# A change to a kernel

A Trainium2 kernel in raw Bass. Each change is traced through the code before it is run; then its result is given, and at the end why.

## The inputs

From the reference program:

~~~python
D_MODEL = 1024
BATCH = 1
SEQ = 256
DEPTH = 2
GRID_W = 64
CTX_LEN = 256
HEAD_DIM = 64
MIX_HEADS = D_MODEL // HEAD_DIM
A_Q_HEADS = MIX_HEADS // 2
A_KV_HEADS = A_Q_HEADS // 4
B_Q_HEADS = MIX_HEADS - A_Q_HEADS
B_KV_HEADS = B_Q_HEADS // 4
WINDOW = 128
BLOCK = 128
NA_ROWS = 8
NA_COLS = 16
NA_QCOLS = 16
NA_KCOLS = NA_QCOLS + NA_COLS
C_HEADS = D_MODEL // (2 * HEAD_DIM)
C_V_DIM = 2 * HEAD_DIM
D_FF = 4 * D_MODEL
ROPE_THETA = 10000.0
EPS = 1e-6
A_QW = A_Q_HEADS * HEAD_DIM
A_KVW = A_KV_HEADS * HEAD_DIM
B_QW = B_Q_HEADS * HEAD_DIM
B_KVW = B_KV_HEADS * HEAD_DIM
EVEN_WIDTHS = (A_QW, A_KVW, A_KVW, B_QW, B_KVW, B_KVW)
EVEN_IN = A_QW + 2 * A_KVW + B_QW + 2 * B_KVW
EVEN_OUT = A_QW + B_QW
C_QKW = C_HEADS * 2 * HEAD_DIM
C_VW = C_HEADS * C_V_DIM
ODD_IN = 2 * C_QKW + C_VW
A_HEADS = 6
A_NOPE = 64
A_ROPE = 32
A_V = 64
Q_LORA = 768
KV_LORA = 256
B_HEADS = 6
DILATED_PATTERNS = ((128, 1), (512, 4), (2048, 16))
C_HEADS_2 = 4
IDX_HEADS = 8
IDX_DIM = 64
def setup_inputs(seed=0):
    out = dict(first_inputs(seed))
    for name, value in second_inputs(seed + 1).items():
        if name != "x":
            out[name + "_2"] = value
    return out
def setup_inputs(seed=0):
    import zlib
    import numpy as np
    out = dict(_drawn_inputs(seed))
    spreads = {}
    factors = {'norm1_g': 5.11,
     'a_sink': 8.0,
     'b_rpb': 8.0,
     'lam_q1': 8.0,
     'lam_k1': 3.142,
     'lam_q2': 3.138,
     'subln_g': 6.192,
     'b_ada_2': 5.642,
     'q_norm_g_2': 8.0,
     'kv_norm_g_2': 8.0}
    for name, (base, spread) in spreads.items():
        noise = np.random.default_rng([zlib.crc32(name.encode()), seed]).standard_normal(out[name].shape)
        drawn = base * np.exp(spread * noise) if base else spread * noise
        out[name] = jnp.asarray(drawn.astype(out[name].dtype))
    for name, factor in factors.items():
        out[name] = (out[name] * factor).astype(out[name].dtype)
    return out
~~~

## The kernel

This version passes the check below. Parts that the changes do not touch are left out, as marked.

~~~python
import math
from contextlib import ExitStack
import concourse.bass as bass
import numpy as np
from concourse import mybir
F32 = mybir.dt.float32
F32R = mybir.dt.float32r
ALU = mybir.AluOpType
ACT = mybir.ActivationFunctionType
AX = mybir.AxisListType
P = 128
D = 1024
KT = D // P
# ... lines 14 to 17 left out
ADA_SLOTS = 4
# ... lines 19 to 29 left out
C_WIN, C_NBR, C_CAU = 1536, 2048, 2560
C_END = 2944
P_CV, P_AB, P_N1, P_N2, P_FIN, P_LNG, P_LNB, P_QN, P_KVN, P_SUB, P_SINK, P_LAM = (
# ... lines 33 to 37 left out
U_L0_MLP = U_L0_OUT + KT
MLP_UNITS = QUARTERS * 16
U_L1 = U_L0_MLP + MLP_UNITS
L1_FM = 16
U_L1_OUT = U_L1 + L1_FM + 8
U_L1_MLP = U_L1_OUT + KT
U_B2 = U_L1_MLP + MLP_UNITS
B2_FM1 = 9
B2_FM2 = 14
B2_UNITS = B2_FM1 + B2_FM2 + 6 + KT + 6 + 1 + 1 + KT
UNITS = U_B2 + 2 * B2_UNITS
FIRST = 5
NARROW = 3
ADA_GROUPS = FIRST + 8
ADA_UNITS = ADA_GROUPS * KT
def ada_width(g):
    return 256 if isinstance(g, int) and g < NARROW else ADA_N
def program(nc, wall, aall, const, prm, xin, rpb, ali, out):
    with ExitStack() as top:
        def sb(name, shape, dt=F32, scope=top):
            return scope.enter_context(nc.sbuf_tensor(name, shape, dt))
        sems = {}
        def sem(name):
            if name not in sems:
                sems[name] = top.enter_context(nc.semaphore(name))
            return sems[name]
        ps = top.enter_context(nc.psum_tensor("ps", [P, 8, 512], F32))
# ... lines 65 to 67 left out
        wlo = sb("wlo", [P, SLOTS, 1024], F32R)
        wk1 = sb("wk1", [P, 4, 512])
        wk2 = sb("wk2", [P, 4, 512])
        RS = sb("RS", [P, 512])
# ... lines 72 to 78 stand in the diff
        nsink = sb("nsink", [P, 8])
        mhalf = sb("mhalf", [P, 1])
        ident = cst[:, C_ID:C_ID + P]
        ones = cst[:, C_ONE:C_ONE + P]
# ... lines 83 to 96 left out
        aring = sb("aring", [P, ADA_SLOTS, GROUP], F32, b1)
# ... lines 98 to 122 left out
        GT = sb("GT", [P, KT, N], F32, b2)
# ... lines 124 to 128 left out
        AL = sb("AL", [P, 10, 384], F32, b2)
        MO = sb("MO", [P, 2, P], F32, b2)
# ... lines 131 to 137 left out
        KOFF, KLEN = (0, P), (P, 2 * P)
        class Norm:
            def __init__(self, src, n, T, width, streams, dst, eps=1e-6, keep=None, ready=None,
                         direct=False):
                self.src, self.n, self.T, self.width, self.eps = src, n, T, width, eps
                self.streams = streams
                self.dst = dst
                self.keep = keep
# ... lines 146 to 152 stand in the diff
            return lambda k: SC[:, scale_row, k:k + 1], lambda k: adacol(s, v, t0 + k)
        Hd = (lambda k: Hh[:, k, :], lambda k: Hl[:, k, :])
        Hdx = (lambda k: Hh[:, k, 0:N], lambda k: Hl[:, k, 0:N])
        Gd = (lambda k: Gh[:, k, :], lambda k: Gl[:, k, :])
        def counted(name, base):
            return lambda k: [(name, base + k + 1)]
        norms = {}
        norms["l0a"] = Norm(xt, 8, 512, D, [(0, *mod(0, 0, 0, 0)), (N, *mod(1, 0, 1, 0))], Hd,
                            ready=lambda k: [("x_landed", 16)])
        norms["l0b"] = Norm(xt, 8, 512, D, [(0, *mod(2, 0, 0, 24)), (N, *mod(3, 0, 1, 24))], Hd,
                            ready=counted("out_added", 0))
        norms["l1a"] = Norm(xt, 8, 512, D, [(0, *mod(4, 1, 0, 0)), (N, *mod(5, 1, 1, 0))], Hd,
                            ready=counted("mlp_added", 25))
        norms["l1b"] = Norm(xt, 8, 256, D, [(0, *mod(6, 1, 0, 24))], Hdx, ready=counted("out_added", 8))
        norms["fin"] = Norm(xt, 8, 256, D, [(0, *mod(8, 2, 2, 0))], Gd, ready=counted("mlp_added", 57),
                            keep=(lambda k: X[:, k, 0:N], lambda k: par[:, P_FIN + k:P_FIN + k + 1], None))
        for l in range(2):
            norms[f"q{l}"] = Norm(lambda k, T: PQ[:, k, 0:T], 6, 256, 768,
                                  [(0, lambda k, l=l: par[:, P_QN + 6 * l + k:P_QN + 6 * l + k + 1], None)],
                                  (lambda k: CQh[:, k, :], lambda k: CQl[:, k, :]),
                                  ready=lambda k: [])
            norms[f"kv{l}"] = Norm(lambda k, T: PQ[:, 6 + k, 0:T], 2, 256, 256,
                                   [(0, lambda k, l=l: par[:, P_KVN + 2 * l + k:P_KVN + 2 * l + k + 1], None)],
                                   (lambda k: CQh[:, 6 + k, :], lambda k: CQl[:, 6 + k, :]),
                                   ready=lambda k: [], direct=True)
            norms[f"ln{l}"] = Norm(xt, 8, 256, D, [(0, *mod(9, 2, 2, 24))] if l == 0 else [],
                                   Gd if l == 0 else None, eps=1e-5, ready=counted("centred", 8 * l), direct=True,
                                   keep=(lambda k: X[:, k, 0:N],
                                         lambda k, l=l: par[:, P_LNG + 8 * l + k:P_LNG + 8 * l + k + 1],
                                         lambda k, l=l: par[:, P_LNB + 8 * l + k:P_LNB + 8 * l + k + 1]))
        order = ["l0a", "l0b", "l1a", "l1b", "fin", "q0", "kv0", "ln0", "q1", "kv1", "ln1"]
        tiles = split_tiles = 0
        for idx, name in enumerate(order):
            n = norms[name]
            n.t0, n.h0, n.idx = tiles, split_tiles, idx
            tiles += n.n
            split_tiles += n.n if n.dst else 0
        class Tile:
            def __init__(self, T, rope, dst, rest=()):
                self.T, self.rope = T, rope
                self.dst = dst if isinstance(dst, list) else [(slice(0, dst.shape[0]), dst)]
                self.rest = rest
        class Proj:
            outs = 0
            ropes = 0
            def __init__(self, u0, tiles):
# ... lines 199 to 201 left out
                Proj.ropes += sum(t.rope is not None for t in tiles)
            def rope_index(self, i):
                return self.r0 + sum(t.rope is not None for t in self.tiles[:i])
# ... lines 205 to 230 left out
        for l in range(2):
            u = U_B2 + l * B2_UNITS
# ... lines 233 to 245 left out
        class Job:
            def __init__(self, q, k, nk, bias, pre, post, v, dst, sink=None, diff=False, gate=None):
                self.q, self.k, self.nk, self.bias, self.pre, self.post = q, k, nk, bias, pre, post
                self.v, self.dst, self.sink, self.diff, self.gate = v, dst, sink, diff, gate
# ... lines 250 to 252 left out
        for kind in range(2):
            for i in range(4):
                for t in range(4):
                    ctx_q = t >= 2
                    t2 = t % 2
                    bias = None
                    if not ctx_q:
                        bias = (two(cst[:, C_WIN + N * t2:C_WIN + N * t2 + N], N) if kind == 0
                                else BI[:, t2, 2 * i:2 * i + 2, :])
                    k0 = N if ctx_q else 0
                    jobs.append(Job(
                        q=[Q0[:, 4 * kind + i, P * t:P * t + P] for r in range(2)],
                        k=[K0[:, kind, r, k0:2 * N] for r in range(2)],
                        nk=2 * N - k0, bias=bias, pre=1.0, post=0.125,
                        v=(lambda kt, r, kind=kind, k0=k0: V0[:, k0 // P + kt, P * kind + 64 * r:P * kind + 64 * r + 64]),
                        dst=(Hh[:, 4 * kind + i, P * t:P * t + P], Hl[:, 4 * kind + i, P * t:P * t + P]),
                        sink=(2 * i if kind == 0 else None)))
        J_L0 = (0, len(jobs))
        for h in range(8):
            for t in range(2):
                jobs.append(Job(
                    q=[Q1[:, h, r, P * t:P * t + P] for r in range(2)],
                    k=[K1[:, h, :] for r in range(2)], nk=2 * N, bias=None, pre=1.0, post=0.125,
                    v=(lambda kt, r, h=h: V1[:, kt, P * h:P * h + P]),
                    dst=(Hh[:, h, P * t:P * t + P], Hl[:, h, P * t:P * t + P]), diff=True))
        J_L1 = (J_L0[1], len(jobs))
        J_B2 = []
        for l in range(2):
            j0 = len(jobs)
            for i in range(3):
                for t in range(2):
                    jobs.append(Job(
                        q=[QA[0:96, 2 * i + r, P * t:P * t + P] for r in range(2)],
                        k=[KA[0:96, 2 * i + r, 0:KLEN[t]] for r in range(2)], nk=KLEN[t],
                        bias=two(cst[:, C_CAU + KOFF[t]:C_CAU + KOFF[t] + KLEN[t]], KLEN[t]),
                        pre=96 ** -0.5, post=1.0,
                        v=(lambda kt, r, i=i: VA[:, kt, 64 * (2 * i + r):64 * (2 * i + r) + 64]),
                        dst=(Gh[:, i, P * t:P * t + P], Gl[:, i, P * t:P * t + P]), gate=GT[:, i, P * t:P * t + P]))
            for i in range(3):
                for t in range(2):
                    jobs.append(Job(
                        q=[QZ[:, i, r, P * t:P * t + P] for r in range(2)],
                        k=[KQ[:, i, 0:KLEN[t]] for r in range(2)], nk=KLEN[t],
                        bias=AL[:, 2 * i:2 * i + 2, KOFF[t]:KOFF[t] + KLEN[t]], pre=0.125, post=1.0,
                        v=(lambda kt, r, i=i: V2[:, kt, N + 64 * (2 * i + r):N + 64 * (2 * i + r) + 64]),
                        dst=(Gh[:, 3 + i, P * t:P * t + P], Gl[:, 3 + i, P * t:P * t + P]),
                        gate=GT[:, 3 + i, P * t:P * t + P]))
            for i in range(2):
                for t in range(2):
                    jobs.append(Job(
                        q=[QZ[:, 3 + i, r, P * t:P * t + P] for r in range(2)],
                        k=[KQ[:, 3 + i, 0:KLEN[t]] for r in range(2)], nk=KLEN[t],
                        bias=AL[:, 6 + 2 * i:8 + 2 * i, KOFF[t]:KOFF[t] + KLEN[t]], pre=0.125, post=1.0,
                        v=(lambda kt, r, i=i: V2[:, kt, 640 * (1 - i) + 64 * r:640 * (1 - i) + 64 * r + 64]),
                        dst=(Gh[:, 6 + i, P * t:P * t + P], Gl[:, 6 + i, P * t:P * t + P]),
                        gate=GT[:, 6 + i, P * t:P * t + P]))
            J_B2.append((j0, len(jobs)))
        GJOB = {g: n for n, g in enumerate(g for g in range(len(jobs)) if jobs[g].gate is not None)}
# ... lines 311 to 314 left out
        for l in range(2):
            norms[f"q{l}"].ready = lambda k, l=l: [("proj_out", p_a[l].o0 + 9), ("rope_out", p_a[l].r0 + 1)]
        @block.sync
        def _(sp):
            def weight(u, slot):
                if not isinstance(u, int) or u >= SLOTS:
                    sp.wait_ge(sem("w_lo"), u - (SLOTS - 1))
                src = wall[u] if isinstance(u, int) else wall[bass.ds(u, 1), :, :].rearrange("a p n -> p (a n)")
                sp.dma_start(raw[:, slot, :], src).then_inc(sem(f"w_landed{slot}"), 16)
            def ada_unit(a, slot):
                if not isinstance(a, int) or a >= ADA_SLOTS:
                    sp.wait_ge(sem("a_used"), a - (ADA_SLOTS - 1))
# ... lines 327 to 338 stand in the diff
                ada_unit(a, a)
            sp.dma_start(X[:, :, :], xin).then_inc(sem("x_landed"), 16)
            for a in range(ADA_SLOTS, 2 * KT):
                ada_unit(a, a % ADA_SLOTS)
            for u in range(SLOTS):
                weight(u, u)
            sp.dma_start(cst[:, C_COS:], const[:, C_COS:]).then_inc(sem("tables_landed"), 16)
            for u in range(SLOTS, U_L0_MLP):
                weight(u, u % SLOTS)
                i = u - SLOTS
                if i < 12:
                    for a in range(2 * KT + 2 * i, 2 * KT + 2 * i + 2):
                        ada_unit(a, a % ADA_SLOTS)
                if i == 2:
                    for qr in range(4):
                        sp.dma_start(BI[64 * (qr % 2):64 * (qr % 2) + 64, qr // 2, :, :],
                                     rpb[:, :, 64 * (3 - qr):64 * (3 - qr) + N]).then_inc(sem("rpb_landed"), 16)
# ... lines 356 to 370 stand in the diff
        @block.scalar
        def _(act):
            def split_hi(u, slot, lap):
                act.wait_ge(sem(f"w_landed{slot}"), 16 * lap)
                if not isinstance(u, int) or u >= SLOTS:
# ... lines 376 to 381 left out
            def ada_rows(g):
                act.wait_ge(sem("a_used"), 8 * g + 8)
                if not isinstance(g, int) or g:
                    act.wait_ge(sem("ada_tr"), g)
                n = ada_width(g)
                act.activation(AR[:, 0:n], ps[:, 6, 0:n], ACT.Copy).then_inc(sem("ar_ready"), 1)
            def square(n, k):
                for name, value in n.ready(k):
                    act.wait_ge(sem(name), value)
                t = n.t0 + k
                if t >= 4:
                    act.wait_ge(sem("sq_used"), t - 3)
                act.activation(SQ[:, t % 4, 0:n.T], n.src(k, n.T), ACT.Square).then_inc(sem("sq"), 1)
# ... lines 395 to 397 left out
            def his(n):
                for k in range(n.n):
                    act.wait_ge(sem("modded"), n.t0 + k + 1)
                    for c0, _, shift in n.streams:
                        c1 = min(c0 + N, n.T)
                        o, m = n.dst[0](k)[:, c0:c1], M[:, (n.t0 + k) % 2, c0:c1]
                        if n.keep or shift is None:
                            ins = act.activation(o, m, ACT.Copy)
                        else:
                            ins = act.activation(o, m, ACT.Identity, bias=shift(k))
                    ins.then_inc(sem("nhi"), 1)
            def evac(pr, i):
# ... lines 410 to 412 left out
                if t.rope is None:
                    for p, dst in t.dst:
                        ins = act.activation(dst, bank[p, 0:t.T], ACT.Copy)
# ... lines 416 to 420 left out
                    act.wait_ge(sem("rope_out"), r - 1)
                ins = act.activation(wk1[0:n, r % 2, 0:N], bank[0:n, 0:N], ACT.Copy)
                for p, dst in t.rest:
                    ins = act.activation(dst, bank[p, N:2 * N], ACT.Copy)
                ins.then_inc(sem("proj_out"), 1)
            def evac_v(u, o0, dsts):
                act.wait_ge(sem("w_used"), u + 1)
                for t, dst in enumerate(dsts):
                    act.activation(dst, ps[:, (o0 + t) % 4, 0:dst.shape[1]], ACT.Copy).then_inc(sem("proj_out"), 1)
            def attend(j0, j1):
                for s in range(j0, j1 + (6 if jobs[j0].diff else 4)):
                    if j0 <= s - 6 < j1 and jobs[s - 6].diff:
                        g = s - 6
                        act.wait_ge(sem("sub_tr"), g - j0 + 1)
                        act.activation(jobs[g].dst[0], ps[:, 5, 0:P], ACT.Identity, scale=SC[:, 12, 0:1])\
# ... lines 436 to 443 left out
                    if j0 <= s - 4 < j1:
# ... lines 445 to 456 left out
                        elif j.gate is None:
                            act.wait_ge(sem("pv_done"), g + 1)
                            act.activation(j.dst[0], ps[:, 6 + g % 2, 0:P], ACT.Copy).then_inc(sem("o_hi"), 1)
                        else:
                            act.wait_ge(sem("o_m"), GJOB[g] + 1)
                            act.activation(j.dst[0], MO[:, g % 2, :], ACT.Copy).then_inc(sem("o_hi"), 1)
                    if s < j1:
# ... lines 464 to 468 left out
                        if j.sink is not None:
                            act.activation(st[:, 8:10], st[:, 8:10], ACT.Exp)
                        for r in range(2):
                            ins = act.activation(E[:, s % 2, r, 0:j.nk], ps[:, 2 * (s % 2) + r, 0:j.nk], ACT.Exp,
# ... lines 473 to 479 stand in the diff
                        split_hi(16 * it + v, v % SLOTS, 4 * it + (v // SLOTS + 1))
                        if j < 8:
                            act.wait_ge(sem("w_used"), 16 * it + (u0 + j + 1))
                            act.wait_ge(sem("hid"), 8 * it + (h0 + j + 1))
                            act.activation(Y[:, j % 2, 0:T], ps[:, HID_BANKS[j % 4], 0:T], ACT.Relu).then_inc(sem("hid_r"), 1)
                            act.wait_ge(sem("hid_r"), 8 * it + (h0 + j + 1))
# ... lines 486 to 494 stand in the diff
            def out_proj(u0, n):
                for i in range(KT):
                    ahead(u0 + i)
# ... lines 498 to 501 left out
            act.activation(stp[:, 0, :, :], par[:, P_CV:P_CV + 24].rearrange("p (k v) -> p k v", v=3), ACT.Exp,
# ... lines 503 to 506 left out
            ada_rows(0)
            ada_rows(1)
# ... lines 509 to 511 left out
            for i in range(L0_FM):
                ahead(U_L0 + i)
                evac(p_l0, i)
                if i == 3:
                    ada_rows(2)
                if i == 7:
                    ada_rows(3)
            for h in range(2):
                ahead(U_L0 + L0_FM + h)
            evac_v(U_L0 + L0_FM + 1, V_L0, [V0[:, t, :] for t in range(4)])
            ada_rows(4)
# ... lines 523 to 529 stand in the diff
                evac(p_l1, i)
            for c in range(4):
                u = U_L1 + L1_FM + 2 * c
                ahead(u)
                ahead(u + 1)
                evac_v(u + 1, V_L1 + 4 * c, [V1[:, t, N * c:N * c + N] for t in range(4)])
# ... lines 536 to 542 stand in the diff
                for i in range(B2_FM1):
                    ahead(u0 + i)
                    evac(p_a[l], i)
                act.wait_ge(sem("rope_out"), p_a[l].r0 + 1)
# ... lines 547 to 552 left out
                squares(norms[f"kv{l}"])
# ... lines 554 to 560 left out
                his(norms[f"kv{l}"])
# ... lines 562 to 564 left out
                for c in range(3):
# ... lines 566 to 569 left out
                    if c == 0:
                        act.wait_ge(sem("nlo"), norms[f"kv{l}"].h0 + 2)
# ... lines 572 to 602 left out
        def _(dve):
# ... lines 604 to 608 left out
            def split_lo(u, slot):
                dve.wait_ge(sem("w_hi"), u + 1)
                dve.tensor_tensor(wlo[:, slot, :], raw[:, slot, :], whi[:, slot, :].bitcast(F32), ALU.subtract)\
                   .then_inc(sem("w_lo"), 1)
# ... lines 613 to 635 stand in the diff
                    link(dve.scalar_tensor_tensor(SC[:, row, :], src, 1.0, par[:, gain:gain + 8], ALU.add, ALU.mult))
            def variance(n):
                dve.wait_ge(sem("sq_used"), n.t0 + n.n)
                tt = n.T // P
                dve.tensor_scalar(VR[:, 0, 0:tt], ps[:, 7, 0:2 * tt:2], 1.0 / n.width, n.eps, ALU.mult, ALU.add)\
                   .then_inc(sem("var"), 1)
            def modulate(n):
                root = ps[:, 7, :]
                def lo(k):
                    dve.wait_ge(sem("nhi"), n.h0 + k + 1)
                    m = M[:, (n.t0 + k) % 2, :]
                    for c0, _, shift in n.streams:
                        c1 = min(c0 + N, n.T)
                        h, o = n.dst[0](k)[:, c0:c1].bitcast(F32), n.dst[1](k)[:, c0:c1]
                        if n.keep or shift is None:
# ... lines 651 to 654 left out
                dve.wait_ge(sem("spread"), n.idx + 1)
                for k in range(n.n):
                    t = n.t0 + k
                    if n.dst and n.h0 + k > 1:
                        dve.wait_ge(sem("nlo"), n.h0 + max(k - 1, 0))
                    src = n.src(k, n.T)
                    if n.keep:
                        x, g, b = n.keep[0](k), n.keep[1](k), n.keep[2]
                        ins = dve.scalar_tensor_tensor(x, src, g, root[:, 0:n.T], ALU.mult, ALU.mult)
                        if b is not None:
# ... lines 665 to 670 left out
                    else:
                        for c0, scale, _ in n.streams:
                            c1 = min(c0 + N, n.T)
                            ins = dve.scalar_tensor_tensor(M[:, t % 2, c0:c1], src[:, c0:c1], scale(k), root[:, c0:c1],
                                                           ALU.mult, ALU.mult)
                    ins.then_inc(sem("modded"), 1)
                    if n.dst and k:
                        lo(k - 1)
                if n.dst:
                    lo(n.n - 1)
            def rope(pr, i):
# ... lines 682 to 686 left out
                    dve.wait_ge(sem("rope_out"), r - 1)
                link(dve.tensor_tensor(wk1[0:n, 2 + r % 2, 0:N], wk1[0:n, r % 2, 0:N], cst[0:n, c:c + N], ALU.mult))
                link(dve.tensor_tensor(wk1[0:n, r % 2, 0:N], ps[0:n, 4 + r % 2, 0:N], cst[0:n, s:s + N], ALU.mult))
                for p, dst in t.dst:
                    ins = dve.tensor_tensor(dst, wk1[p, 2 + r % 2, 0:N], wk1[p, r % 2, 0:N], ALU.add)
                ins.then_inc(sem("rope_out"), 1)
# ... lines 693 to 699 left out
            def attend(j0, j1):
                for s in range(j0, j1 + (6 if jobs[j0].diff else 5)):
                    if j0 <= s - 6 < j1 and jobs[s - 6].diff:
                        g = s - 6
                        dve.wait_ge(sem("sub_hi"), g - j0 + 1)
                        dve.scalar_tensor_tensor(jobs[g].dst[1], ps[:, 5, 0:P], SC[:, 12, 0:1],
                                                 jobs[g].dst[0].bitcast(F32), ALU.mult, ALU.subtract)\
                           .then_inc(sem("sub_lo"), 1)
                    if j0 <= s - 5 < j1:
                        g = s - 5
                        j = jobs[g]
                        if not j.diff:
                            dve.wait_ge(sem("o_hi"), HL[g])
                            src = MO[:, g % 2, :] if j.gate is not None else ps[:, 6 + g % 2, 0:P]
                            dve.tensor_tensor(j.dst[1], src, j.dst[0].bitcast(F32), ALU.subtract)\
                               .then_inc(sem("o_lo"), 1)
                    if j0 <= s - 4 < j1 and jobs[s - 4].gate is not None:
# ... lines 717 to 722 left out
                    if s < j1:
# ... lines 724 to 727 left out
                        if j.bias is not None:
                            nb = j.bias.shape[2]
                            w = ps[:, b0:b0 + 2, 0:nb]
                            if j.pre == 1.0:
                                link(dve.tensor_tensor(w, w, j.bias, ALU.add))
                            else:
                                link(dve.scalar_tensor_tensor(w, w, j.pre, j.bias, ALU.mult, ALU.add))
                        link(dve.tensor_reduce(st[:, 0:2], ps[:, b0:b0 + 2, 0:j.nk], AX.X, ALU.max))
                        if j.sink is None:
# ... lines 737 to 743 left out
                    if j0 <= s - 1 < j1:
# ... lines 745 to 748 left out
                        if j.sink is not None:
# ... lines 750 to 796 left out
            def gated(s, t0, T):
                def add(i, bank):
                    for v in range(T // N):
                        x = X[:, i, N * v:N * v + N]
                        ins = dve.scalar_tensor_tensor(x, bank[:, N * v:N * v + N], adacol(s, v, t0 + i), x,
# ... lines 802 to 808 stand in the diff
                        dve.tensor_tensor(HIDl[:, j, 0:T], M[:, j % 2, 0:T], HIDh[:, j, 0:T].bitcast(F32),
                                          ALU.subtract).then_inc(sem("hid"), 1)
                    for j in range(16):
                        v = u0 + j + AHEAD
                        split_lo(16 * it + v, v % SLOTS)
                        if j < 8:
                            dve.wait_ge(sem("hid_r"), 8 * it + (h0 + j + 1))
                            dve.wait_ge(sem("hid"), 8 * it + (h0 + j + 1))
                            dve.tensor_tensor(M[:, j % 2, 0:T], Y[:, j % 2, 0:T], Y[:, j % 2, 0:T], ALU.mult)\
                               .then_inc(sem("hid_a"), 1)
                            dve.wait_ge(sem("hid_a"), 8 * it + (h0 + j + 1))
                            lo(j)
                        else:
# ... lines 822 to 828 stand in the diff
            dve.memset(lam[:, 5:6], 0.0).then_inc(sem("hid"), 1)
            dve.memset(lam[:, 6:7], 0.0).then_inc(sem("hid"), 1)
            dve.memset(lam[:, 7:8], 0.0).then_inc(sem("mlp_added"), 1)
# ... lines 832 to 834 left out
            dve.tensor_tensor(scs[:, :, 0:3], par[:, P_CV:P_CV + 24].rearrange("p (k v) -> p k v", v=3),
                              stp[:, 0, :, :], ALU.mult).then_inc(sem("scs_ready"), 1)
            link(dve.tensor_scalar(nsink[:, :], par[:, P_SINK:P_SINK + 8], -1.0, None, ALU.mult))
            dve.tensor_tensor(lam[:, 0:2], par[:, P_LAM:P_LAM + 2], par[:, P_LAM + 2:P_LAM + 4], ALU.mult)\
               .then_inc(sem("lam_prod"), 1)
            link(dve.tensor_scalar(SC[:, 12, 0:1], par[:, P_SUB:P_SUB + 1], 1.0 - LAM_INIT, None, ALU.mult))
            dve.wait_ge(sem("lam_e"), 1)
# ... lines 842 to 849 stand in the diff
            for u in range(AHEAD):
                split_lo(u, u)
# ... lines 852 to 863 stand in the diff
            add_out(U_L0_OUT, 0, gated(0, 16, 512))
            scale_row(2, 0, 0, 32, P_N2)
# ... lines 866 to 873 stand in the diff
            variance(norms["l1a"])
            modulate(norms["l1a"])
            steps(p_l1, 0, L1_FM)
            for v in range(8):
                ahead(U_L1 + L1_FM + v)
            attend(*J_L1)
# ... lines 880 to 887 stand in the diff
            scale_row(11, 2, 2, 40, None)
            variance(norms["fin"])
            modulate(norms["fin"])
            for l in range(2):
                u0 = U_B2 + l * B2_UNITS
# ... lines 893 to 898 left out
                variance(norms[f"kv{l}"])
                steps(p_b[l], 7, 9)
                modulate(norms[f"kv{l}"])
# ... lines 902 to 909 left out
                    dve.scalar_tensor_tensor(GT[:, i, :], PQ[:, i, :], 1.0, GT[:, i, :], ALU.add, ALU.mult)
                    topk_round(l, i)
                steps(p_uq[l], 0, 6)
# ... lines 913 to 919 stand in the diff
                    x = X[:, i, 0:N]
                    link(dve.tensor_scalar(x, x, ALPHA, None, ALU.mult))
                    return dve.scalar_tensor_tensor(x, bank[:, 0:N], SC[:, 10 + l, i:i + 1], x, ALU.mult, ALU.add)
# ... lines 923 to 931 left out
        def _(pool):
            def root(dst, src, T):
                return pool.tensor_tensor(dst, src, mhalf[:, 0:1].to_broadcast([P, T]), ALU.pow)
            def roots(n):
                if not n.direct:
                    acc = RS[:, 0:n.T]
                    pool.wait_ge(sem("sq_used"), n.t0)
                    for k in range(1, n.n - 1):
                        t = n.t0 + k
                        pool.wait_ge(sem("sq"), t + 1)
                        prev = acc if k > 1 else SQ[:, n.t0 % 4, 0:n.T]
                        pool.tensor_tensor(acc, prev, SQ[:, t % 4, 0:n.T], ALU.add)\
                            .then_inc(sem("sq_used"), 2 if k == 1 else 1)
                        pool.wait_ge(sem("sq_used"), t + 1)
                pool.wait_ge(sem("var"), n.idx + 1)
                root(VR[:, 1, 0:n.T // P], VR[:, 0, 0:n.T // P], n.T // P).then_inc(sem("rstd"), 1)
# ... lines 948 to 973 left out
            pool.wait_ge(sem("mhalf_set"), 1)
            roots(norms["l0a"])
# ... lines 976 to 985 left out
            roots(norms["l0b"])
            roots(norms["l1a"])
            pool.wait_ge(sem("nlo"), norms["l1a"].h0 + 8)
# ... lines 989 to 991 left out
            roots(norms["l1b"])
            roots(norms["fin"])
            pool.wait_ge(sem("nlo"), norms["fin"].h0 + 8)
# ... lines 995 to 1007 stand in the diff
                for k in range(1, KT):
                    pool.wait_ge(sem("out_added"), 16 + 8 * l + k + 1)
                    prev = RS[:, 0:N] if k > 1 else X[:, 0, 0:N]
                    pool.tensor_tensor(RS[:, 0:N], prev, X[:, k, 0:N], ALU.add).then_inc(sem("tile_summed"), 1)
                    pool.wait_ge(sem("tile_summed"), 7 * l + k)
                roots(norms[f"ln{l}"])
        @block.tensor
        def _(pe):
# ... lines 1016 to 1021 left out
            def ada_mm(a, kt, slot, lap, g):
                pe.wait_ge(sem(f"a_landed{slot}"), 16 * lap)
                if kt == 0 and (not isinstance(g, int) or g):
                    pe.wait_ge(sem("ar_ready"), g)
                n = ada_width(g)
                for j in range(4):
                    ins = pe.matmul(ps[32 * j:32 * j + 32, 6, 0:n], scs[:, kt, :],
                                    aring[:, slot, n * j:n * j + n], start=(kt == 0), stop=(kt == KT - 1))
                ins.then_inc(sem("a_used"), 1)
            def ada_turn(g):
                pe.wait_ge(sem("ar_ready"), g + 1)
                if not isinstance(g, int) or g:
                    pe.wait_ge(sem("ada_ready"), g)
                for c in range(ada_width(g) // P):
                    ins = pe.transpose(ps[:, 7, P * c:P * c + P], AR[:, P * c:P * c + P], ident)
                ins.then_inc(sem("ada_tr"), 1)
            def sums(n):
                if n.idx:
                    pe.wait_ge(sem("modded"), n.t0)
# ... lines 1041 to 1045 left out
                if n.direct:
                    for k in range(n.n):
                        pe.wait_ge(sem("sq"), n.t0 + k + 1)
                        part(SQ[:, (n.t0 + k) % 4, :], k == 0, k == n.n - 1).then_inc(sem("sq_used"), 1)
                else:
                    pe.wait_ge(sem("sq_used"), n.t0 + n.n - 1)
                    part(RS, True, False)
                    pe.wait_ge(sem("sq"), n.t0 + n.n)
                    part(SQ[:, (n.t0 + n.n - 1) % 4, :], False, True).then_inc(sem("sq_used"), 1)
            def spread(n):
                pe.wait_ge(sem("rstd"), n.idx + 1)
# ... lines 1057 to 1060 left out
            def rot(pr, i):
                t = pr.tiles[i]
                if t.rope is None:
# ... lines 1064 to 1068 left out
                    pe.wait_ge(sem("rope_out"), r - 1)
# ... lines 1070 to 1077 left out
            def project(pr, lo, hi, x, kts=KT, ready=None, after=None):
                groups = [range(i, i + 1) for i in range(lo, hi)]
                if ready is not None:
                    groups = [range(0, TOGETHER)] + groups[TOGETHER:]
                for group in groups:
# ... lines 1083 to 1086 left out
                    for k in range(kts):
                        if group[0] == 0 and ready is not None:
                            pe.wait_ge(sem("nlo"), ready + k + 1)
                        for i in group:
                            T = pr.tiles[i].T
# ... lines 1092 to 1095 left out
                    for i in group:
                        rots(pr, i, ready is not None)
# ... lines 1098 to 1116 left out
            def attend(j0, j1):
                for s in range(j0, j1 + (5 if jobs[j0].diff else 3)):
# ... lines 1119 to 1141 left out
                    if j0 <= s - 3 < j1:
# ... lines 1143 to 1147 left out
                        if g - 2 >= j0:
                            if j.diff:
                                pe.wait_ge(sem("sub_sq"), g - 2 - J_L1[0] + 1)
                            elif j.gate is None:
# ... lines 1152 to 1173 left out
            def project_out(u0, o0, T, x):
                for i in range(KT):
                    u = u0 + i
                    pe.wait_ge(sem("w_lo"), u + 1)
                    if i >= 4:
                        pe.wait_ge(sem("out_added"), o0 + i - 3)
                    for k in range(KT):
# ... lines 1181 to 1187 stand in the diff
                            pe.wait_ge(sem("w_lo"), 16 * it + (u0 + j + 1))
                            i = j - 8
                            if j in range(4, 8):
                                pe.wait_ge(sem("hid"), 8 * it + (2 + h0 + j - 3))
                            elif i >= 2:
                                pe.wait_ge(sem("mlp_added"), 8 * it + (1 + h0 + i - 1))
                            elif i >= 0:
                                pe.wait_ge(sem("mlp_added"), 8 * it + (1 + h0))
                        for k in range(KT):
                            if group[0] == 0:
                                pe.wait_ge(sem("nlo"), ready + k + 1)
                            if group[0] == 8:
                                pe.wait_ge(sem("hid"), 8 * it + (2 + h0 + k + 1))
                            for j in group:
                                b = ((Hh, Hl) if j < 8 else (HIDh, HIDl))
                                bank = HID_BANKS[j % 4] if j < 8 else 2 + j % 2
                                ins = mm3(ps[:, bank, 0:T], wtile((u0 + j) % SLOTS, P * k, P),
                                          (b[0][:, k, 0:T], b[1][:, k, 0:T]), k == 0, k == KT - 1)
# ... lines 1206 to 1215 stand in the diff
            def ada_static(a):
                ada_mm(a, a % KT, a % ADA_SLOTS, a // ADA_SLOTS + 1, a // KT)
            pe.wait_ge(sem("cst_landed"), 16)
# ... lines 1219 to 1221 left out
            for a in range(2 * KT):
# ... lines 1223 to 1225 left out
                    pe.wait_ge(sem("var"), 1)
                if a % KT == KT - 1:
                    ada_turn(a // KT)
            pe.wait_ge(sem("ada_ready"), 2)
            spread(norms["l0a"])
            def ada_between(i):
                if i in (5, 9):
                    ada_turn(i // 4 + 1)
                for a in range(2 * KT + 2 * i, 2 * KT + 2 * i + 2):
                    ada_static(a)
            project(p_l0, 0, L0_FM, Hx, ready=norms["l0a"].h0, after=ada_between)
            values(U_L0 + L0_FM, V_L0, 4, Hx, after=lambda h: ada_between(L0_FM + h))
            ada_turn(4)
            pe.wait_ge(sem("proj_out"), V_L0 + 4)
            pe.wait_ge(sem("rope_out"), 5)
            pe.wait_ge(sem("ada_ready"), FIRST)
            pe.wait_ge(sem("l0_zeros"), 1)
            attend(*J_L0)
            pe.wait_ge(sem("o_lo"), HL[J_L0[1] - 1])
# ... lines 1245 to 1252 stand in the diff
            for c in range(4):
                values(U_L1 + L1_FM + 2 * c, V_L1 + 4 * c, 4, Hx)
            pe.wait_ge(sem("proj_out"), V_L1 + 16)
            pe.wait_ge(sem("rope_out"), p_l1.r0 + 16)
            pe.wait_ge(sem("l1_zeros"), 1)
            attend(*J_L1)
            pe.wait_ge(sem("sub_lo"), 16)
# ... lines 1260 to 1267 stand in the diff
                u0 = U_B2 + l * B2_UNITS
                project(p_a[l], 0, B2_FM1, Gx, ready=norms["fin" if l == 0 else "ln0"].h0)
                project(p_b[l], 0, 4, Gx)
# ... lines 1271 to 1274 left out
                sums(norms[f"kv{l}"])
                project(p_b[l], 7, 9, Gx)
                spread(norms[f"kv{l}"])
# ... lines 1278 to 1289 left out
                pe.wait_ge(sem("nlo"), norms[f"q{l}"].h0 + 6)
                project(p_uq[l], 0, 6, Cx, kts=6)
                pe.wait_ge(sem("nlo"), norms[f"kv{l}"].h0 + 2)
# ... lines 1293 to 1311 left out
                pe.wait_ge(sem("rope_out"), p_uq[l].r0 + 6)
                pe.wait_ge(sem("kr_done"), l + 1)
# ... lines 1314 to 1363 left out
def ada_stream(a):
    w = np.concatenate([a["ada_w"][0], a["ada_w"][1], a["w_ada_2"][0], a["w_ada_2"][1]], axis=1)
    w = w.reshape(KT, P, -1)
    units = np.zeros((ADA_GROUPS, KT, P, GROUP), w.dtype)
    c = 0
    for g in range(ADA_GROUPS):
# ... lines 1370 to 1373 left out
def constants():
# ... lines 1375 to 1403 left out
    ali = np.zeros((P, 10, 384), np.float32)
    for h in range(10):
# ... lines 1406 to 1408 left out
        ali[:, h, 0:P] = x[0:P, 0:P]
        ali[:, h, P:] = x[P:]
    return c, ali
def parameters(a):
    p = np.zeros((P, P_END), np.float32)
    p[:, P_CV:P_CV + 24] = np.stack([cols(a["c"][0]), cols(a["c_ctx"]), cols(a["c_2"][0])], axis=2).reshape(P, 24)
    p[:, P_AB:P_AB + 144] = cols(np.concatenate([a["ada_b"][0], a["ada_b"][1], a["b_ada_2"][0], a["b_ada_2"][1]]))
# ... lines 1416 to 1429 left out
def kernel(**inputs):
# ... lines 1431 to 1433 left out
    const, ali = constants()
# ... lines 1435 to 1437 left out
    arrays = {
        "wall": weight_stream(a), "aall": ada_stream(a), "const": const, "prm": parameters(a),
        "xin": np.concatenate([tokens(a["x"][0]), tokens(a["ctx"][0])], axis=2), "rpb": rpb, "ali": ali,
# ... lines 1441 to 1449 left out
~~~

## The check

Each version is built for the chip and then run in the instruction-level simulator with its race detector on. The run must end, and the outputs must be finite and agree with the reference within bounds. A version can fail by a data race, a semaphore race, a deadlock, NaN or inf, wrong values, a read of memory that it has not written, or a refusal by the build. The simulator fills memory that was never written with NaN and refuses most reads of bytes that still belong to an earlier tile.

## Change 1, to the kernel above

~~~diff
--- before.py
+++ after.py
@@ -72,7 +72,7 @@
         VR = sb("VR", [P, 2, 4])
         cst = sb("cst", [P, C_END])
         par = sb("par", [P, P_END])
-        ada = sb("ada", [P, 3, 3, 48])
+        ada = sb("ada", [P, 3, 3 * 48])
         SC = sb("SC", [P, 24, 8])
         small = sb("small", [P, 4, 16])
         lam = sb("lam", [P, 8])
@@ -146,7 +146,7 @@
                 self.ready = ready
                 self.direct = direct
         def adacol(s, v, t):
-            return ada[:, s, v, t:t + 1]
+            return ada[:, v, 48 * s + t:48 * s + t + 1]
         def xt(k, T):
             return X[:, k, 0:T]
         def mod(scale_row, s, v, t0):
@@ -327,12 +327,12 @@
                 n = 4 * ada_width(a // KT if isinstance(a, int) else a)
                 src = aall[a, :, 0:n] if isinstance(a, int) else aall[bass.ds(a, 1), :, :].rearrange("a p n -> p (a n)")
                 sp.dma_start(aring[:, slot, 0:n], src).then_inc(sem(f"a_landed{slot}"), 16)
-            def mlp_loads(u0, a0):
+            def mlp_loads(u0, a0=None):
                 with sp.Fori(0, QUARTERS) as it:
                     for j in range(16):
                         weight(16 * it + (u0 + j), (u0 + j) % SLOTS)
-                        if j % 2:
-                            ada_unit(8 * it + (a0 + j // 2), (a0 + j // 2) % ADA_SLOTS)
+                        if a0 is not None:
+                            ada_unit(16 * it + (a0 + j), (a0 + j) % ADA_SLOTS)
             sp.dma_start(par[:, :], prm).then_inc(sem("par_landed"), 16)
             sp.dma_start(cst[:, 0:C_COS], const[:, 0:C_COS]).then_inc(sem("cst_landed"), 16)
             for a in range(ADA_SLOTS):
@@ -356,15 +356,19 @@
             mlp_loads(U_L0_MLP, FIRST * KT)
             for u in range(U_L1, U_L1_MLP):
                 weight(u, u % SLOTS)
-            mlp_loads(U_L1_MLP, (FIRST + 4) * KT)
+            mlp_loads(U_L1_MLP)
             for u in range(U_B2, UNITS):
                 weight(u, u % SLOTS)
                 if u == U_B2 + 8:
                     sp.wait_ge(sem("mlp_added"), 65)
-                    sp.dma_start(AL[:, :, :], ali).then_inc(sem("ali_landed"), 16)
+                if 0 <= u - (U_B2 + 8) < 10:
+                    h = u - (U_B2 + 8)
+                    sp.dma_start(AL[:, h, :], ali[:, h, :]).then_inc(sem("ali_landed"), 16)
                 if u == U_B2 + B2_UNITS + 8:
                     sp.wait_ge(sem("m_done"), J_B2[0][1])
-                    sp.dma_start(AL[:, 6:10, :], ali[:, 6:10, :]).then_inc(sem("ali_landed"), 16)
+                if 0 <= u - (U_B2 + B2_UNITS + 8) < 4:
+                    h = 6 + u - (U_B2 + B2_UNITS + 8)
+                    sp.dma_start(AL[:, h, :], ali[:, h, :]).then_inc(sem("ali_landed"), 16)
             sp.wait_ge(sem("modded"), norms["ln1"].t0 + 8)
             sp.dma_start(out, X[:, :, 0:N]).then_inc(sem("stored"), 16)
             sp.wait_ge(sem("stored"), 16)
@@ -473,7 +477,7 @@
                                                  bias=st[:, 2 + r:3 + r], scale=j.post,
                                                  accum_out=st[:, 4 + r:5 + r])
                         ins.then_inc(sem("x_done"), 1)
-            def mlp(u0, h0, T, g0, n):
+            def mlp(u0, h0, T, n, g0=None):
                 def quarter(it, last=None):
                     for j in range(16):
                         v = u0 + j + AHEAD
@@ -486,9 +490,12 @@
                             act.activation(HIDh[:, j, 0:T], Y[:, j % 2, 0:T], ACT.Square).then_inc(sem("hid_h"), 1)
                         elif last and j > 8:
                             square(last, j - 9)
+                        if j == 8 and g0:
+                            ada_rows(2 * it + g0)
                     if last:
                         square(last, 7)
-                    ada_rows(1 * it + g0)
+                    if g0:
+                        ada_rows(2 * it + (g0 + 1))
                 with act.Fori(0, QUARTERS - 1) as it:
                     quarter(it)
                 quarter(QUARTERS - 1, n)
@@ -523,7 +530,7 @@
             attend(*J_L0)
             out_proj(U_L0_OUT, norms["l0b"])
             his(norms["l0b"])
-            mlp(U_L0_MLP, 0, 512, FIRST, norms["l1a"])
+            mlp(U_L0_MLP, 0, 512, norms["l1a"], FIRST)
             his(norms["l1a"])
             for i in range(L1_FM):
                 ahead(U_L1 + i)
@@ -536,7 +543,7 @@
             attend(*J_L1)
             out_proj(U_L1_OUT, norms["l1b"])
             his(norms["l1b"])
-            mlp(U_L1_MLP, 32, 256, FIRST + 4, norms["fin"])
+            mlp(U_L1_MLP, 32, 256, norms["fin"])
             his(norms["fin"])
             for l in range(2):
                 u0 = U_B2 + l * B2_UNITS
@@ -613,23 +620,22 @@
             def ahead(u):
                 if u + AHEAD < UNITS:
                     split_lo(u + AHEAD, (u + AHEAD) % SLOTS)
-            def ada_cols(g, s, gl, vecs):
+            def ada_cols(g):
                 dve.wait_ge(sem("ada_tr"), g + 1)
                 c = ada_width(g) // P
                 src = ps[:, 7, 0:ada_width(g)].rearrange("p (c j r) -> p r j c", c=c, j=4)
-                for v in vecs:
-                    if isinstance(gl, int):
-                        t = 8 * min(gl, NARROW) + 12 * max(gl - NARROW, 0)
-                        dst = ada[:, s, v, t:t + 4 * c]
-                        bias = par[:, P_AB + 48 * s + t:P_AB + 48 * s + t + 4 * c]
+                for v in range(3):
+                    if isinstance(g, int):
+                        t = 8 * min(g, NARROW) + 12 * max(g - NARROW, 0)
+                        dst, bias = ada[:, v, t:t + 4 * c], par[:, P_AB + t:P_AB + t + 4 * c]
                     else:
-                        dst = ada[:, s, v, bass.ds(12 * gl, 12)]
-                        bias = par[:, bass.ds(12 * gl + (P_AB + 48 * s), 12)]
+                        t = 12 * g - 4 * NARROW
+                        dst, bias = ada[:, v, bass.ds(t, 12)], par[:, bass.ds(t + P_AB, 12)]
                     ins = dve.tensor_tensor(dst.rearrange("p (j c) -> p j c", j=4), src[:, v, :, :],
                                             bias.rearrange("p (j c) -> p j c", j=4), ALU.add)
                 ins.then_inc(sem("ada_ready"), 1)
             def scale_row(row, s, v, t0, gain):
-                src = ada[:, s, v, t0:t0 + 8]
+                src = ada[:, v, 48 * s + t0:48 * s + t0 + 8]
                 if gain is None:
                     link(dve.tensor_scalar(SC[:, row, :], src, 1.0, None, ALU.add))
                 else:
@@ -802,7 +808,7 @@
                                                        ALU.mult, ALU.add)
                     return ins
                 return add
-            def mlp(u0, h0, T, s, g0, s_next, vecs):
+            def mlp(u0, h0, T, s, g0=None):
                 with dve.Fori(0, QUARTERS) as it:
                     def lo(j):
                         dve.wait_ge(sem("hid_h"), 8 * it + (h0 + j + 1))
@@ -822,7 +828,10 @@
                             i = j - 8
                             dve.wait_ge(sem("w_used"), 16 * it + (u0 + j + 1))
                             gated(s, 40, T)(i, ps[:, 2 + i % 2, :]).then_inc(sem("mlp_added"), 1)
-                    ada_cols(1 * it + g0, s_next, it, vecs)
+                        if j == 10 and g0:
+                            ada_cols(2 * it + g0)
+                    if g0:
+                        ada_cols(2 * it + (g0 + 1))
             dve.memset(scs[:, :, :], 0.0).then_inc(sem("dve_link"), 1)
             linked[0] += 1
             dve.memset(mhalf[:, :], -0.5).then_inc(sem("mhalf_set"), 1)
@@ -842,8 +851,8 @@
             link(dve.tensor_tensor(lam[:, 4:5], lam[:, 3:4], lam[:, 2:3], ALU.subtract))
             link(dve.tensor_scalar(lam[:, 4:5], lam[:, 4:5], -LAM_INIT, None, ALU.add))
             variance(norms["l0a"])
-            ada_cols(0, 0, 0, (0, 1))
-            ada_cols(1, 0, 1, (0, 1))
+            ada_cols(0)
+            ada_cols(1)
             dve.wait_ge(sem("ada_ready"), 2)
             scale_row(0, 0, 0, 8, P_N1)
             scale_row(1, 0, 1, 8, P_N1)
@@ -852,12 +861,12 @@
             modulate(norms["l0a"])
             dve.wait_ge(sem("tables_landed"), 16)
             steps(p_l0, 0, 6)
-            ada_cols(2, 0, 2, (0, 1))
+            ada_cols(2)
             steps(p_l0, 6, L0_FM)
-            ada_cols(3, 0, 3, (0, 1))
+            ada_cols(3)
             for h in range(2):
                 ahead(U_L0 + L0_FM + h)
-            ada_cols(4, 0, 4, (0, 1))
+            ada_cols(4)
             dve.wait_ge(sem("rpb_done"), 1)
             attend(*J_L0)
             dve.wait_ge(sem("ada_ready"), FIRST)
@@ -866,8 +875,8 @@
             scale_row(3, 0, 1, 32, P_N2)
             variance(norms["l0b"])
             modulate(norms["l0b"])
-            mlp(U_L0_MLP, 0, 512, 0, FIRST, 1, (0, 1))
-            dve.wait_ge(sem("ada_ready"), FIRST + 4)
+            mlp(U_L0_MLP, 0, 512, 0, FIRST)
+            dve.wait_ge(sem("ada_ready"), ADA_GROUPS)
             scale_row(4, 1, 0, 8, P_N1 + 8)
             scale_row(5, 1, 1, 8, P_N1 + 8)
             scale_row(6, 1, 0, 32, P_N2 + 8)
@@ -880,8 +889,7 @@
             add_out(U_L1_OUT, 8, gated(1, 16, 256))
             variance(norms["l1b"])
             modulate(norms["l1b"])
-            mlp(U_L1_MLP, 32, 256, 1, FIRST + 4, 2, (2,))
-            dve.wait_ge(sem("ada_ready"), ADA_GROUPS)
+            mlp(U_L1_MLP, 32, 256, 1)
             scale_row(8, 2, 2, 8, None)
             scale_row(9, 2, 2, 32, None)
             scale_row(10, 2, 2, 16, None)
@@ -913,7 +921,7 @@
                 ahead(u0 + 43)
                 ahead(u0 + 44)
                 if l == 0:
-                    dve.wait_ge(sem("ali_landed"), 16)
+                    dve.wait_ge(sem("ali_landed"), 160)
                 dve.wait_ge(sem("sb_done"), l + 1)
                 attend(*J_B2[l])
                 def add(i, bank, l=l):
@@ -995,13 +1003,14 @@
             zeros([lambda r: QZ[:, :, r, :], lambda r: KI[:, r, :]], "b2_zeros")
             pool.wait_ge(sem("b2_zeros"), 1)
             for l in range(2):
+                roots(norms[f"q{l}"])
+                roots(norms[f"kv{l}"])
+                pool.wait_ge(sem("rstd"), norms[f"kv{l}"].idx + 1)
                 pool.wait_ge(sem("rope_out"), p_a[l].r0 + 1)
                 pool.tensor_copy(KA[64:96, :, :], KK[64:96, None, :].to_broadcast([32, 6, N])).then_inc(sem("kr_done"), 1)
                 pool.wait_ge(sem("kr_done"), l + 1)
-                roots(norms[f"q{l}"])
-                roots(norms[f"kv{l}"])
                 pool.wait_ge(sem("sel_done"), l + 1)
-                pool.wait_ge(sem("ali_landed"), 16 * (l + 1))
+                pool.wait_ge(sem("ali_landed"), 16 * (10 + 4 * l))
                 pool.tensor_tensor(AL[:, 6:10, :], AL[:, 6:10, :], SEL[:, None, :].to_broadcast([P, 4, 384]), ALU.add)\
                     .then_inc(sem("sb_done"), 1)
                 attend(*J_B2[l])
@@ -1181,7 +1190,7 @@
                         ins = mm3(ps[:, i % 4, 0:T], wtile(u % SLOTS, P * k, P), (x[0](k)[:, 0:T], x[1](k)[:, 0:T]),
                                   k == 0, k == KT - 1)
                     ins.then_inc(sem("w_used"), 1)
-            def mlp(u0, h0, T, ready, a0, g0):
+            def mlp(u0, h0, T, ready, g0=None):
                 with pe.Fori(0, QUARTERS) as it:
                     for group in [range(0, TOGETHER)] + [range(j, j + 1) for j in range(TOGETHER, 16)]:
                         for j in group:
@@ -1206,10 +1215,14 @@
                                 if k == KT - 1:
                                     ins.then_inc(sem("w_used"), 1)
                         for j in group:
-                            if j % 2:
-                                a = a0 + j // 2
-                                ada_mm(None, j // 2, a % ADA_SLOTS, 2 * it + (a // ADA_SLOTS + 1), 1 * it + g0)
-                    ada_turn(1 * it + g0)
+                            if g0:
+                                a = g0 * KT + j
+                                ada_mm(None, j % KT, a % ADA_SLOTS, 4 * it + (a // ADA_SLOTS + 1),
+                                       2 * it + (g0 + j // KT))
+                                if j == 9:
+                                    ada_turn(2 * it + g0)
+                    if g0:
+                        ada_turn(2 * it + (g0 + 1))
             Hx = (lambda k: Hh[:, k, :], lambda k: Hl[:, k, :])
             Gx = (lambda k: Gh[:, k, :], lambda k: Gl[:, k, :])
             Cx = (lambda k: CQh[:, k, :], lambda k: CQl[:, k, :])
@@ -1245,8 +1258,8 @@
             project_out(U_L0_OUT, 0, 512, Hx)
             sums(norms["l0b"])
             spread(norms["l0b"])
-            mlp(U_L0_MLP, 0, 512, norms["l0b"].h0, FIRST * KT, FIRST)
-            pe.wait_ge(sem("ada_ready"), FIRST + 4)
+            mlp(U_L0_MLP, 0, 512, norms["l0b"].h0, FIRST)
+            pe.wait_ge(sem("ada_ready"), ADA_GROUPS)
             sums(norms["l1a"])
             spread(norms["l1a"])
             project(p_l1, 0, L1_FM, Hx, ready=norms["l1a"].h0)
@@ -1260,8 +1273,7 @@
             project_out(U_L1_OUT, 8, 256, Hx)
             sums(norms["l1b"])
             spread(norms["l1b"])
-            mlp(U_L1_MLP, 32, 256, norms["l1b"].h0, (FIRST + 4) * KT, FIRST + 4)
-            pe.wait_ge(sem("ada_ready"), ADA_GROUPS)
+            mlp(U_L1_MLP, 32, 256, norms["l1b"].h0)
             sums(norms["fin"])
             spread(norms["fin"])
             for l in range(2):
~~~

### Trace

1. Hunks in order.
 - `ada` goes from `[P, 3, 3, 48]` to `[P, 3, 3 * 48]`, same bytes; `adacol` becomes `ada[:, v, 48*s + t]`.
 - SP `mlp_loads`: one ada unit per weight in the first MLP, none in the second.
 - SP: `AL` is loaded in 10 DMAs, later reloaded in 4, all on `ali_landed`.
 - ACT `mlp`: `ada_rows` at j == 8 and at quarter end, only with `g0`.
 - DVE `ada_cols(g)`: global column index, all three vectors; `scale_row` re-indexed. DVE `mlp`: `ada_cols` at j == 10 and at the end. Waits become `ADA_GROUPS` after MLP 1; the wait after MLP 2 goes. `ali_landed` wait is 160.
 - Pool: roots before the `KA` copy, a wait on `rstd`, `ali_landed` 16*(10+4l).
 - PE `mlp`: one `ada_mm` per j (bank 6), `ada_turn` (bank 7) at j == 9 and at the end; waits move likewise.

2. Group and column arithmetic. `ADA_GROUPS = FIRST + 8` is 13. MLP 1 handles `2*it+5` and `2*it+6`; over it = 0..3 (the passing `2 * QUARTERS * 4` bookkeeping of four groups per MLP gives QUARTERS = 4) that is 5..12. Static t: g=0→0, 1→8, 2→16, 3→24, 4→36. Dynamic t = 12g − 12: g=5→48, g=8→84, g=12→132, ending at 144. Group 4 ends at 48, so there is neither gap nor overlap. The bias uses `P_AB + t`; `parameters` fills 144 columns in that same order. Highest read is `scale_row(11, 2, 2, 40)`: 96+40..143, in range.

3. Is vector 2 defined in all groups? `scs[:, :, 0:3]` is written from `par`, the rest memset, and `ada_mm` uses all 32 columns of `scs[:, kt, :]`. So row r = 2 of each 32-row block is a real product for every group. `src[:, v, :, :]` has shape [P, 4, c], matching dst and bias "(j c)". Closed.

4. Ring of `aring`. MLP 1 unit is 16it+40+j, slot (40+j)%4. SP before it loaded 0..15 and 16+2i up to 39, so 40 follows. PE lap: `4*it + (a//4+1)`: it=0,j=0→11, and unit 40 is its slot's 11th load. it=2,j=5: unit 77, 77//4+1=20; 8+45//4+1=20. Last: unit 103→26; 12+55//4+1=26. The DRAM index 103 is below 104.

5. Handshake, first quarter. PE j=0..7 makes group 5 in bank 6; kt 0 waits `ar_ready` 5, already reached. ACT at j=8 runs `ada_rows(5)`: `a_used` ≥ 48, `ada_tr` ≥ 5. PE's j=8 `ada_mm` waits `ar_ready` ≥ 6, so bank 6 is not rewritten while ACT reads it. PE at j=9 runs `ada_turn(5)`: `ar_ready` 6, `ada_ready` 5. DVE at j=10 runs `ada_cols(5)`: `ada_tr` 6. ACT at the end: `ada_rows(6)` with `a_used` 56, `ada_tr` 6. PE `ada_turn(6)`: `ar_ready` 7, `ada_ready` 6, so bank 7 is free. DVE ends with `ada_tr` 7. Quarter 3 does 11 and 12 with ACT's plain integers; `ada_rows(12)` waits `a_used` 104, which is 13*8.

6. Could those waits form a cycle with the weight stream? The lap formula `4*it + (v // SLOTS + 1)` for 16 units gives SLOTS = 4. SP's weight j follows ada unit j−1, needing `a_used` ≥ a0+j−4, so PE's `ada_mm` j−5 at latest. With AHEAD up to 4, ACT's j=8 `split_hi` needs weight 12, hence ada 11, hence `ada_mm` 7. That PE step comes before the PE's own wait on ACT's j=8. For the group of the first TOGETHER (at most four hidden banks), weight 3 needs only ada units of the previous quarter. At quarter end ACT's j=15 needs weight 19 at most, hence `ada_mm` 14. PE's last ada wait, on ACT's end, is the turn after 15. AHEAD's value is left out; the bound used is that it cannot exceed four slots. No cycle.

7. DVE against PE at j=10: DVE raises `mlp_added` for i=2 before `ada_cols`, and its `ada_tr` comes from PE j=9. Before it, DVE waits `w_used` of unit j=10, so PE is already past the turn. In the last quarter ACT's j=9 `square(0)` waits `mlp_added` 26, DVE's j=8, which needs PE's j=8 matmuls, not its later ada wait. `square(7)` needs SQ slots, freed by Pool's sums, not by PE's later `sums`. Closed.

8. Does the earlier `ada_turn(5)` overwrite the l0b root in bank 7 that `modulate` reads? PE's group 0 waits `nlo` for all 8 tiles; `nlo` follows `nhi` and `modded`, the reads. So j = 9 is after the reads. After MLP 1, PE waits `ada_ready` 13 before `sums(l1a)` writes bank 7, covering `ada_cols(12)`. In MLP 2 bank 7 has no ada use, so the removed wait had nothing left to protect; `sums(fin)` still waits `modded` for the l1b reads.

9. `ada` reads beside writes: MLP 1's `gated(0, 40, T)` reads columns 40..47, writes start at 48. `scale_row(4..)` follows DVE's `ada_ready` 13, and ACT's shifts follow `modded`. Rows 8..11 are read after that same wait, which all 13 increments must meet.

10. `AL`. Ten DMAs at u = U_B2+8..17, all after `mlp_added` 65 on the same queue, so earlier occupants are protected as far as printed. The Trainium skill's DMA page warns that in-flight DMAs sharing a semaphore make an intermediate count ambiguous; 160 is the complete total of ten, and the next four are issued only after `m_done` J_B2[0][1]. Could those four help the 160 wait? That `m_done` needs layer 0 attention, which DVE enters after 160 and `sb_done`. Pool's second wait is 224 = 160 + 64. The weight at U_B2+17 needs `w_lo` of about U_B2+14, long before `ahead(u0 + 43)`, so no deadlock. Heads 0..9 and 6..9 are covered exactly.

11. Pool reorder. Do the roots need `kr_done`? PE's printed wait on it, `pe.wait_ge(sem("kr_done"), l + 1)`, follows `spread(kv)` and the uq projection; `variance(kv)` waits `sq_used`. So roots can run first. `rstd` after kv0 is the 7th root: idx 6 + 1. After kv1 it is 10 = 9+1. The copy still waits `rope_out` before reading `KK`, and Pool reaches `roots(ln0)` only after it, so layer 1 cannot overwrite `KK` through ln0 sooner. Other `KK` users and `kr_done` waits, if any, are in lines left out.

12. Operands: `ds(t, 12)` with a scaled, subtracted expression has precedents in `u - (SLOTS - 1)` and `8 * g + 8`; call arguments match the new signatures on ACT, DVE and PE. Each new `ada_cols` has one PSUM input and writes SBUF fp32. No fault is met.

13. Weighing: the riskiest new access is the mid-quarter transpose into bank 7, closed by `pe.wait_ge(sem("nlo"), ready + k + 1)` and by `ada_ready`. The moved `KA` copy keeps some unseen neighbours. The forecast is that it passes.

Verdict before the run: it passes the check (chance of passing: 86 in 100).

### Result

The version passed the check.

## Why change 1 passed

A near version failed with a data race:

~~~text
RaceCondition: Serialization hazard (Pool instruction with Q7 core 4 reading SBUF partitions 64-79 then Pool instruction with Q7 core 0 reading SBUF partitions 64-79): the earlier instruction is Pool instruction #138 and engine Pool is only synchronized with Pool instructions through #137 when the current instruction issues; two Q7 cores both reading, or both writing, the same 16 SBUF partitions at the same time can corrupt data and hang the Pool engine (seen on trn2 hardware). Make the Pool engine wait for the earlier instruction's completion before it issues the current one.
Earlier instruction:
[cut]
~~~

From that version to this one:

~~~diff
--- before.py
+++ after.py
@@ -1006,4 +1006,5 @@
                 roots(norms[f"q{l}"])
                 roots(norms[f"kv{l}"])
+                pool.wait_ge(sem("rstd"), norms[f"kv{l}"].idx + 1)
                 pool.wait_ge(sem("rope_out"), p_a[l].r0 + 1)
                 pool.tensor_copy(KA[64:96, :, :], KK[64:96, None, :].to_broadcast([32, 6, N])).then_inc(sem("kr_done"), 1)
~~~

It could most easily have broken in the reordered Pool block. `roots(norms[f"kv{l}"])` ends with a `pow` whose operands span all 128 partitions from 0, so core 4 reads 64-79. With `rope_out` already reached, the next Pool compute instruction is the `pool.tensor_copy` that reads `KK[64:96, None, :]`. Its operand starts at partition 64, so core 0 reads 64-79.

The line between them is `pool.wait_ge(sem("rstd"), norms[f"kv{l}"].idx + 1)`. The root itself increments `rstd`, so 7 for l = 0 and 10 for l = 1 mean that root has completed. The `rope_out` wait cannot replace it: that value belongs to `p_a[l]`, not to the kv root.

The near version lacks only that wait. Its message reports core 4 and then core 0 reading partitions 64-79, with Pool synchronized only through #137. The earlier #138 is likely the kv root and the later instruction the copy; the ids are not mapped to lines. The deciding rule is the message's: two cores must not read the same 16 partitions at once. The GPSIMD page states that consecutive Pool instructions are no barrier between cores, but the hazard it names is a read of what another core wrote, not two reads.

After the copy, `pool.wait_ge(sem("kr_done"), l + 1)` guards the opposite order.

On a chip. No chip run of this version is shown, and a pass in the simulator leaves that open.

The trace in hindsight. The forecast was right. Step 11 reached the right block and counted the wait correctly as 7 and 10, but it tested only deadlock and reuse of `KK`. It never asked which Q7 cores read partitions 64-79, so the line that decides the case went unexplained; step 13 ranked the bank 7 transpose as riskiest and left the copy with "unseen neighbours".

Step 2 is false in its source: "the passing `2 * QUARTERS * 4` bookkeeping" is printed nowhere. The value 4 follows from the old second base `FIRST + 4` after one group per quarter.

The other counts, in steps 4 to 7 and 10, recompute. Step 6 rested on an unseen AHEAD and step 11 on unseen `KK` users; the pass settles both for the simulator.

To carry over. When Pool instructions are reordered, compare the start partitions of neighbours that touch the same rows: from a start-0 instruction to one starting at partition 64, check that the Pool engine waits for the earlier one's completion before it issues the later one.
